# A change to a kernel

A Trainium2 kernel in Tile. Each change is traced through the code before it is run; then its result is given, and at the end why.

## The inputs

From the reference program:

~~~python
D_MODEL = 4096
BATCH = 1
SEQ = 256
DEPTH = 1
DEC_BATCH = 8
DEC_SEQ = 1
PAST_LEN = 2048
PAGE_SIZE = 128
D_MIX = D_MODEL
A_WIDTH = D_MIX // 4
A_HEADS = 8
A_HEAD_DIM = A_WIDTH // A_HEADS
A_PATTERNS = ((128, 1), (512, 4), (2048, 16))
A_WIN_MAX = 2048
B_WIDTH = D_MIX // 4
B_POOLS = (2, 4, 8, 16)
B_GROUPS = 4
B_GROUP_W = B_WIDTH // B_GROUPS
B_BUF = 15
C_WIDTH = D_MIX // 2
C_HEADS = 16
C_HEAD_DIM = C_WIDTH // C_HEADS
C_CONV = 4
C_CHUNK = 64
IN_SPLITS = (A_WIDTH, A_WIDTH, A_WIDTH, A_WIDTH, B_WIDTH, B_WIDTH,
             C_WIDTH, C_WIDTH, C_WIDTH, C_WIDTH, C_HEADS, C_HEADS)
D_IN = 4 * A_WIDTH + 2 * B_WIDTH + 4 * C_WIDTH + 2 * C_HEADS
RMS_EPS = 1e-6
kernel_name = 'hybrid_dilated_pool_gdn_step'
_drawn_inputs = setup_inputs
def setup_inputs(seed: int = 0) -> dict:
    key = jax.random.key(seed)
    ks = jax.random.split(key, 18)
    f32 = jnp.float32
    a_buf = min(A_WIN_MAX, PAST_LEN)
    def nrm(k, shape, scale=1.0):
        return jax.random.normal(k, shape, f32) * scale
    return {
        'x_prompt': nrm(ks[0], (BATCH, SEQ, D_MODEL)),
        'x_sample': nrm(ks[1], (DEC_BATCH, DEC_SEQ, D_MODEL)),
        'cache_win_k': nrm(ks[2], (DEPTH, DEC_BATCH, a_buf, A_HEADS, A_HEAD_DIM)),
        'cache_win_v': nrm(ks[3], (DEPTH, DEC_BATCH, a_buf, A_HEADS, A_HEAD_DIM)),
        'state_pool': nrm(ks[4], (DEPTH, DEC_BATCH, B_BUF, B_WIDTH)),
        'state_conv': nrm(ks[5], (DEPTH, DEC_BATCH, C_CONV - 1, 3 * C_WIDTH)),
        'state_delta': nrm(ks[6], (DEPTH, DEC_BATCH, C_HEADS, C_HEAD_DIM, C_HEAD_DIM), 0.1),
        'norm_w': 1.0 + nrm(ks[7], (DEPTH, D_MODEL), 0.02),
        'w_in': nrm(ks[8], (DEPTH, D_MODEL, D_IN), D_MODEL ** -0.5),
        'conv_w': nrm(ks[9], (DEPTH, C_CONV, 3 * C_WIDTH), C_CONV ** -0.5),
        'a_log': jnp.log(jax.random.uniform(ks[10], (DEPTH, C_HEADS), f32, 1.0, 16.0)),
        'dt_bias': nrm(ks[11], (DEPTH, C_HEADS), 0.1),
        'delta_norm_w': 1.0 + nrm(ks[12], (DEPTH, C_HEAD_DIM), 0.02),
        'pool_w': nrm(ks[13], (DEPTH, B_GROUPS, B_GROUP_W, B_GROUP_W), B_GROUP_W ** -0.5),
        'pool_scale': 1.0 + nrm(ks[14], (DEPTH, B_WIDTH), 0.02),
        'w_out': nrm(ks[15], (DEPTH, D_MIX, D_MODEL), D_MIX ** -0.5),
        'final_norm_w': 1.0 + nrm(ks[16], (D_MODEL,), 0.02),
    }
def setup_inputs(seed=0):
    import zlib
    import numpy as np
    out = dict(_drawn_inputs(seed))
    spreads = {}
    factors = {}
    for name, (base, spread) in spreads.items():
        noise = np.random.default_rng([zlib.crc32(name.encode()), seed]).standard_normal(out[name].shape)
        drawn = base * np.exp(spread * noise) if base else spread * noise
        out[name] = jnp.asarray(drawn.astype(out[name].dtype))
    for name, factor in factors.items():
        out[name] = (out[name] * factor).astype(out[name].dtype)
    return out
~~~

## The kernel

This version passes the check below. Parts that the changes do not touch are left out, as marked.

~~~python
import numpy as np
import concourse.bass as bass
import concourse.tile as tile
from concourse import mybir
F32 = mybir.dt.float32
F32R = mybir.dt.float32r
AF = mybir.ActivationFunctionType
ALU = mybir.AluOpType
AX = mybir.AxisListType
P = 128
NP = 256
NB = 8
NT = NP + NB
NK = 32
KC = 8
NCH = NK // KC
AH, CH = 8, 16
# ... lines 18 to 20 left out
N_IN = 113
N_OUT = 32
NEG = -1.0e30
def tile_plan():
    plan = [("ab", 0)] + [("k", h) for h in range(CH)]
# ... lines 26 to 34 left out
class Seg:
    def __init__(self, ap, size):
        self.ap, self.free, self.open, self.size = ap, [(0, size)], True, size
    def take(self, o, n):
        i = next(i for i, f in enumerate(self.free) if f[0] == o)
        size = self.free.pop(i)[1]
# ... lines 41 to 50 left out
        self.free = out
    def empty(self):
        return self.free == [(0, self.size)]
# ... lines 54 to 60 left out
        self.eng, self.fixed, self.each, self.pointer, self.used = eng, fixed, each, pointer, 0.0
# ... lines 62 to 72 left out
class Builder:
    def __init__(self, nc, tc, d, pools):
        self.nc, self.tc, self.d = nc, tc, d
        self.pool, self.r1p, self.xp, self.psp, self.drp = pools
        self.gens, self.evacs = [], []
        self.done = set()
# ... lines 79 to 91 stand in the diff
        self.r1 = [self.r1p.tile([P, 2, NT], F32, tag=f"r1_{h}", name=f"xr{h}") for h in range(CH)]
        arena = self.pool.tile([P, ARENA], F32, name="arena")
# ... lines 94 to 99 stand in the diff
        for s in self.segs:
            if s.open:
                for o, size in s.free:
                    if size >= n and (best is None or size < best[0]):
                        best = (size, s, o)
        if best is None:
            return None
        _, s, o = best
        s.take(o, n)
        return Buf(s, o, n)
    def get(self, n):
        while True:
            b = self.try_alloc(n)
            if b is not None:
                return b
            yield
# ... lines 116 to 128 left out
    def now(self, n):
        b = self.try_alloc(n)
        assert b is not None, ("no room", n)
        return b
    def rel(self, *bufs):
        if self.later:
            self.later.append(lambda: self.rel(*bufs))
            return
        for b in bufs:
            assert b.live
            b.live = False
            b.seg.release(b.off, b.n)
    def bank(self):
        while not self.banks:
            yield
        return self.banks.pop(0)
    def relb(self, *bs):
        if self.later:
            self.later.append(lambda: self.relb(*bs))
            return
# ... lines 149 to 154 stand in the diff
            yield
    def mm(self, out, lhsT, rhs, start=True, stop=True):
        self.later.append(lambda: self.t.matmul(out, lhsT=lhsT, rhs=rhs, start=start, stop=stop))
# ... lines 158 to 160 left out
    def flush(self):
        todo, self.later = self.later, []
        for f in todo:
            f()
    def tt(self, out, a, b, op):
        self.v.tensor_tensor(out=out, in0=a, in1=b, op=op)
    def ts(self, out, a, s1, op0, s2=None, op1=None):
        if op1 is None:
            self.v.tensor_scalar(out=out, in0=a, scalar1=s1, scalar2=None, op0=op0)
        else:
            self.v.tensor_scalar(out=out, in0=a, scalar1=s1, scalar2=s2, op0=op0, op1=op1)
    def stt(self, out, a, s, b, op0, op1, accum=None):
        kw = {} if accum is None else {"accum_out": accum}
        self.v.scalar_tensor_tensor(out=out, in0=a, scalar=s, in1=b, op0=op0, op1=op1, **kw)
    def act(self, out, in_, func, **kw):
        self.s.activation(out=out, in_=in_, func=func, **kw)
# ... lines 177 to 187 left out
        self.ones = take(128)
        self.rstd = take(NT)
        self.nw = take(NK)
        self.fnw = take(NK)
# ... lines 192 to 195 left out
        self.half = take(2)
# ... lines 197 to 200 left out
        self.al = take(2)
# ... lines 202 to 213 left out
    def late_const(self):
# ... lines 215 to 219 left out
        self.cst = [self.now(192) for _ in range(2)]
# ... lines 221 to 224 left out
        for i in range(2):
            g.dma_start(out=self.cst[i].ap, in_=d["scT"][:, i * 192:(i + 1) * 192])
        g.dma_start(out=self.cmask.ap, in_=d["cmask"])
        c = [self.cols.ap[:, i * 32:(i + 1) * 32] for i in range(10)]
        self.gc, self.bt, self.eg, self.neg, self.sse, self.bk2, self.rk, self.kdc, self.gL, self.egl = c
# ... lines 230 to 267 stand in the diff
        which, b, part = j // 128, (j // 16) % 8, j % 16
        n = 2047 * 1024 // 16
        src = self.d["ck" if which == 0 else "cv"][b].rearrange("s c -> (s c)")
        dst = self.d["o_wk" if which == 0 else "o_wv"][b].rearrange("s c -> (s c)")
        self.sy.dma_start(
            out=dst[part * n:(part + 1) * n].rearrange("(r c) -> r c", r=16),
            in_=src[1024 + part * n:1024 + (part + 1) * n].rearrange("(r c) -> r c", r=16),
        )
# ... lines 276 to 309 stand in the diff
        self.act(self.XH[:, k, :], x, AF.Copy, scale=w)
        self.stt(self.XL[:, k, :], x, w, self.XH[:, k, :].bitcast(F32), ALU.mult, ALU.subtract)
    def square_x(self, q):
        if q == 0:
            self.ssum = [self.now(NT), self.now(NT)]
        sq = self.now(4 * NT)
        a = sq.ap.rearrange("p (k n) -> p k n", k=4)
        for i in range(2):
            self.act(a[:, 2 * i:2 * i + 2], self.r1[2 * q + i], AF.Square)
        if q == 0:
            self.v.tensor_reduce(out=self.ssum[0].ap, in_=a.rearrange("p k n -> p n k"), axis=AX.X, op=ALU.add)
        else:
            t = self.now(NT)
            self.v.tensor_reduce(out=t.ap, in_=a.rearrange("p k n -> p n k"), axis=AX.X, op=ALU.add)
            self.tt(self.ssum[q % 2].ap, self.ssum[(q - 1) % 2].ap, t.ap, ALU.add)
            self.rel(t)
        self.rel(sq)
    def x_norm(self):
# ... lines 328 to 333 stand in the diff
    def norm_from(self, ps, out):
        self.act(out, ps, AF.Sqrt, scale=1.0 / (NK * P), bias=self.eps)
        self.v.reciprocal(out=out, in_=out)
# ... lines 337 to 350 stand in the diff
        self.stt(z.ap, th.ap, 1.0, z.ap, ALU.add, ALU.mult)
        self.rel(th)
# ... lines 353 to 357 left out
    def ev_conv(self, kind, h, ps):
        ct = {"q": 0, "k": 16, "v": 32}[kind] + h
        oi = h if kind == "k" else 16 + 2 * h + (kind == "v")
        ci, cj = divmod(oi, 8)
        cst, cstage = self.cst[ci % 2].ap, self.cstage[ci % 2].ap
        e, cb, tb = yield from self.get_all(292, 288, 288)
        z = None
        if kind != "k":
            z = yield from self.get(NT)
# ... lines 367 to 369 left out
        self.g.tensor_copy(out=st[:, :, 0:3],
# ... lines 371 to 383 stand in the diff
        for j in range(1, 4):
            self.stt(c, ext[:, j:j + 288], self.cw[:, ct * 4 + j:ct * 4 + j + 1], c, ALU.mult, ALU.add)
        self.rel(e)
# ... lines 387 to 408 left out
    def ev_ab(self, ps):
        ab = self.now(NT)
# ... lines 411 to 430 stand in the diff
        yield
        one = yield from self.get(128)
        self.v.memset(one.ap, 1.0)
        for t in range(2):
            self.v.tensor_tensor_scan(out=a[0:CH, t * P:(t + 1) * P], data0=one.ap[0:CH],
# ... lines 436 to 439 left out
        self.s_gc = self.drp.tile([CH, NP], F32, name="s_gc")
        self.s_eb = self.drp.tile([2, CH, NB], F32, name="s_eb")
        self.sy.dma_start(out=self.s_gc, in_=a[0:CH, 0:NP])
        self.sy.dma_start(out=self.s_eb[0], in_=a[0:CH, NP:NT])
        self.sy.dma_start(out=self.s_eb[1], in_=a[32:48, NP:NT])
# ... lines 445 to 453 left out
        self.rel(ab)
        self.done.add("gates")
        yield
        self.act(self.eg, self.gc, AF.Exp)
        yield
# ... lines 459 to 465 stand in the diff
            self.stt(D.ap[:, w], gcb.ap[:, w], self.gc[:, 2 * h + t:2 * h + t + 1], self.cmask.ap,
                     ALU.subtract, ALU.min)
        self.act(D.ap, D.ap, AF.Exp)
    def kk(self, h):
# ... lines 470 to 476 stand in the diff
        for t in range(2):
            k = kt[:, t * P:(t + 1) * P]
            self.mm(b[:, t * P:(t + 1) * P], k, k)
        c = slice(2 * h, 2 * h + 2)
        self.g.tensor_copy(out=self.gL[:, c], in_=gcb.ap[:, P - 1::P])
# ... lines 482 to 518 left out
    def invert(self):
# ... lines 520 to 547 left out
        for hb in range(4):
            self.start(self.assemble(hb))
        yield
    def assemble(self, hb):
# ... lines 552 to 555 left out
        c0 = 8 * hb
# ... lines 557 to 571 left out
        self.s.copy(out=xt[96:128], in_=b[96:128, 0:256])
# ... lines 573 to 628 left out
    def sample_worker(self):
        yield from self.wait("stab", *[("E", h) for h in range(CH)])
        bufs = yield from self.get_all(512, 512, 512, 512, 8)
        while self.sample_next < 2 * CH:
            i = self.sample_next
            self.sample_next += 1
            yield from self.sample(i // 2, i % 2, *bufs)
# ... lines 636 to 641 stand in the diff
        E = [kt[:, NT + t * P:NT + (t + 1) * P] for t in range(2)]
# ... lines 643 to 658 left out
        self.mm(b[:, 0:P], E[0], R.ap[:, w[0]])
        for t in range(2):
            self.mm(bq[:, w[t]], kt[:, w[t]], q.ap[:, w[t]])
            self.tr(bq[:, NP + t * P:NP + (t + 1) * P], q.ap[:, w[t]])
# ... lines 663 to 668 stand in the diff
        yield
        self.s.copy(out=S.ap[:, w[0]], in_=b[:, 0:P])
        self.relb(b)
        for t in range(2):
            self.stt(D.ap[:, w[t]], bq[:, w[t]], col(self.bk2, t), D.ap[:, w[t]], ALU.mult, ALU.mult)
# ... lines 674 to 686 left out
        self.s.copy(out=Y.ap[:, w[1]], in_=b[:, 0:P])
# ... lines 688 to 694 left out
        self.sy.dma_start(out=self.d["o_dp"][h], in_=S.ap[:, w[1]])
# ... lines 696 to 725 left out
    def put_mix(self, mt, base, m, c0, c1):
        hi, lo = mt[:, base + c0:base + c1], mt[:, base + NT + c0:base + NT + c1]
        self.s.copy(out=hi, in_=m.ap[:, c0:c1])
        yield
        self.tt(lo, m.ap[:, c0:c1], hi.bitcast(F32), ALU.subtract)
        yield
    def sample_tab(self):
# ... lines 733 to 740 stand in the diff
                         in_=self.kall.rearrange("d (h b) -> d h b", b=NB // 2))
        yield
        b = yield from self.bank()
        self.mm(b[:, 0:1], sqb.ap, self.ones[:, 0:1])
# ... lines 745 to 759 left out
        self.s.copy(out=self.stab.ap, in_=b[:, 0:384])
        self.relb(b)
        self.rel(cb)
        self.done.add("stab")
        yield
# ... lines 765 to 777 stand in the diff
        junk = [jk.ap[:, i * P:(i + 1) * P] for i in range(4)]
        c0 = h * NB + f * n
        hs = slice(c0, c0 + n)
        eg, a1, a2 = (self.stab.ap[:, i * P + c0:i * P + c0 + n] for i in range(3))
# ... lines 782 to 795 left out
        self.sy.dma_start(out=self.d["o_ds"][h, :, f * 512:(f + 1) * 512], in_=Sb.ap)
# ... lines 797 to 802 left out
    def sample_end(self):
# ... lines 804 to 819 left out
        yield from self.wait(*[("g", h) for h in range(CH)])
# ... lines 821 to 854 left out
        self.s.copy(out=vt.ap, in_=b2[:, 0:NP])
# ... lines 856 to 870 left out
        self.s.copy(out=pt.ap, in_=b[:, 0:384])
# ... lines 872 to 890 left out
        self.s.copy(out=t[:, 0:NT], in_=m.ap)
# ... lines 892 to 894 left out
    def attn_s(self, h, rep):
# ... lines 896 to 899 left out
        loads = [("kg", i) for i in range(4)] + [("vg", i) for i in range(4)]
        here = []
        def ahead(n):
            while loads and len(here) < n:
                t = free.pop() if free else self.try_alloc(5 * P)
# ... lines 905 to 919 stand in the diff
        self.rel(rep)
# ... lines 921 to 942 stand in the diff
        self.v.tensor_reduce(out=s.ap[:, 21:22], in_=sc, axis=AX.X, op=ALU.max)
# ... lines 944 to 952 left out
        self.mm(b[:, 0:1], mrow[0:1, 0:128], self.ones[0:1, 0:1])
        yield
        self.act(s.ap[:, 22:23], b[:, 0:1], AF.Copy, scale=-SCALE)
        self.relb(b)
# ... lines 957 to 974 stand in the diff
        self.tt(junk[2], junk[2], junk[3], ALU.add)
        self.tt(junk[0], junk[0], junk[1], ALU.add)
        self.tt(junk[0], junk[0], junk[2], ALU.add)
        b = yield from self.bank()
        self.mm(b[:, 0:NB], junk[0], self.ssel)
# ... lines 980 to 986 left out
        self.tt(g.ap[:, NP:NT], s.ap[:, 32:40], g.ap[:, NP:NT], ALU.mult)
        self.rel(jk, s)
        self.nas_run -= 1
        self.have(CH + h, g)
        yield
# ... lines 992 to 998 stand in the diff
        g = t // 2
        w = 2 << g
# ... lines 1001 to 1007 stand in the diff
            nb = (n0, n1)[lv % 2]
            self.tt(nb.ap[:, sh:], cur[:, sh:], cur[:, :NP - sh], ALU.add)
            self.s.copy(out=nb.ap[:, 0:sh], in_=cur[:, 0:sh])
            cur = nb.ap
# ... lines 1012 to 1019 left out
        self.stt(p.ap[:, NP:NT], s8, 1.0 / w, u.ap[:, NP:NT], ALU.mult, ALU.subtract)
        self.rel(n0, n1, f, sp, u)
        self.pu[t] = p
        self.done.add(("pu", t))
        yield
# ... lines 1025 to 1031 stand in the diff
            b = yield from self.bank()
            for ct in range(2):
                self.mm(b[:, 0:NT], pw.ap[:, ct * 256 + dt * P:ct * 256 + (dt + 1) * P], self.pu[2 * g + ct].ap,
# ... lines 1035 to 1038 left out
        for dt in range(2):
# ... lines 1040 to 1043 left out
            self.relb(bs[dt])
            self.have(CH + AH + t, m)
            yield
    def ev_y(self, m, ps):
# ... lines 1048 to 1090 stand in the diff
            v0, s0 = self.v.used, self.s.used
            try:
                next(g)
            except StopIteration:
                (self.evacs if g in self.evacs else self.gens).remove(g)
            cost = (self.v.used - v0, self.s.used - s0)
            self.guess[key] = tuple(max(x, y) for x, y in zip(cost, self.guess.get(key, (0.0, 0.0))))
            for i in range(2):
                self.credit[i] -= cost[i]
            if g in self.gens and max(cost) > .05:
# ... lines 1101 to 1107 stand in the diff
        kind, i = self.plan[m]
        if kind == "ab":
            self.start(self.ev_ab(ps), True)
        elif kind in ("q", "k", "v"):
# ... lines 1112 to 1117 left out
        elif kind in ("g", "ga", "gb"):
# ... lines 1119 to 1139 left out
                if i % 2:
                    self.start(self.pool_g(i // 2))
# ... lines 1142 to 1180 stand in the diff
                    self.start(self.a_tab())
                    self.sy.dma_start(out=self.d["o_po"], in_=self.d["sp"][:, 1:, :])
                    self.sy.dma_start(out=self.d["o_co"], in_=self.d["sc"][:, 1:, :])
                self.step()
            if m >= N_IN:
                if m == N_IN and c == 0:
                    self.mix2 = self.xp.tile([P, CH, 2 * NT], F32R, tag="xl", name="mix2")
# ... lines 1188 to 1194 left out
                guard = 0
                while not all(k in self.mix for k in range(c * KC, (c + 1) * KC)) or (c < 2 and "C" not in self.done):
# ... lines 1197 to 1202 stand in the diff
                    guard += 1
                    assert guard < 400, (sorted(self.mix), self.done)
# ... lines 1205 to 1239 stand in the diff
CAP = (1.5, 1.6)
def build_kernel(nc, tc, d):
    with tc.manual_schedule():
        with tc.tile_pool(name="pool", bufs=1) as pool, tc.tile_pool(name="r1p", bufs=1) as r1p, \
                tc.tile_pool(name="xp", bufs=1) as xp, \
                tc.tile_pool(name="psp", bufs=1, space=bass.MemoryType.PSUM) as psp, \
                tc.tile_pool(name="drp", bufs=1, space=bass.MemoryType.DRAM) as drp:
# ... lines 1247 to 1252 left out
def _constants():
# ... lines 1254 to 1267 left out
    sc = np.zeros((NB, 16, 21), np.float32)
# ... lines 1269 to 1281 left out
    return np.concatenate([np.arange(16, 32), np.stack([np.arange(16), np.arange(32, 48)], axis=1).ravel()])
def _rows():
    return np.concatenate([np.arange(1920, 2048), np.arange(1536, 1920, 4), np.arange(0, 1536, 16)])
def _layouts(inp):
    f = {k: np.asarray(v) for k, v in inp.items()}
    a = _constants()
# ... lines 1288 to 1303 stand in the diff
    a["nw"] = f["norm_w"][0].reshape(NK, P).T
    a["fnw"] = f["final_norm_w"].reshape(NK, P).T
    a["cw"] = f["conv_w"][0].reshape(4, 48, P).transpose(2, 1, 0).reshape(P, 192)
    a["al"] = np.stack([f["a_log"][0], f["dt_bias"][0]], axis=1)
# ... lines 1308 to 1311 left out
    for n, src in (("kg", "cache_win_k"), ("vg", "cache_win_v")):
# ... lines 1313 to 1352 left out
~~~

## The check

Each version is built for the chip and then run in the instruction-level simulator with its race detector on. The run must end, and the outputs must be finite and agree with the reference within bounds. A version can fail by a data race, a semaphore race, a deadlock, NaN or inf, wrong values, a read of memory that it has not written, or a refusal by the build. The simulator fills memory that was never written with NaN and refuses most reads of bytes that still belong to an earlier tile. Tile gives a tile its slot at its first write; tiles of one tag take their slots in the order in which the code first writes them, while other ready work may be reordered; a deadlock over slots is found when the kernel is built. The race detector takes semaphore waits and drains, with what follows from them, as order. Queue order serves between TensorE's matmuls and transposes, except in the row-tile case below; on another engine it does not order a compute instruction's write after an earlier compute instruction's read, whatever the distance. It also counts as data races, when nothing orders them, two engines on one PSUM bank and 32-partition quadrant, reads included; two matmuls from different row tiles of one tiling mode into one bank and quadrant; and two Pool instructions in which different Q7 cores both read or both write the same 16 partitions, the cores being counted from each operand's start partition. A wait on an engine's compute instruction covers its earlier compute instructions. Most reads of SBUF or PSUM bytes last written under another tensor's name are refused, padding included.

## Change 1, to the kernel above

~~~diff
--- before.py
+++ after.py
@@ -79,13 +79,15 @@
         self.v = Meter(nc.vector, .07, .00104, .06)
         self.s = Meter(nc.scalar, .2, .00083, .09)
         self.g, self.t, self.sy = nc.gpsimd, nc.tensor, nc.sync
+        self.ld = (nc.sync, nc.scalar, nc.gpsimd)[LDQ]
         self.guess = {}
         self.later = []
         self.credit = [0.0, 0.0]
+        self.tick = 0
     def setup_space(self):
         n = self.n = {}
-        self.H = [self.pool.tile([P, KC * 128], F32R, name=f"wh{i}") for i in range(3)]
-        self.L = [self.pool.tile([P, KC * 128], F32R, name=f"wl{i}") for i in range(3)]
+        self.H = [self.pool.tile([P, KC * 128], F32R, name=f"wh{i}") for i in range(HB)]
+        self.L = [self.pool.tile([P, KC * 128], F32R, name=f"wl{i}") for i in range(HB)]
         self.raw = [self.pool.tile([P, 2 * KC * 128], F32, name=f"raw{i}") for i in range(3)]
         self.XH = self.xp.tile([P, NK, NT], F32R, tag="xh", name="xh")
         self.XL = self.xp.tile([P, NK, NT], F32R, tag="xl", name="xl")
@@ -94,6 +96,8 @@
         self.segs = [Seg(arena, ARENA)]
         self.main_ps = [self.psp.tile([P, 512], F32, name=f"mps{i}") for i in range(3)]
         self.banks = [self.psp.tile([P, 512], F32, name=f"sps{i}") for i in range(5)]
+        self.first_ps = self.main_ps + self.banks[:4]
+        self.banks = self.banks[4:]
         self.mix = {}
     def try_alloc(self, n):
         best = None
@@ -149,6 +153,9 @@
         self.banks.extend(bs)
     def wait(self, *flags):
         while not all(f in self.done for f in flags):
+            yield
+    def due(self, slot):
+        while self.tick < slot + DMA_WAIT:
             yield
     def pause(self, n):
         for _ in range(n):
@@ -230,38 +237,56 @@
     def setup_stream(self):
         self.chunks = []
         self.loads = []
-        groups = [[0, 1, 2]] + [[m] for m in range(3, N_IN)]
-        groups += [[N_IN, N_IN + 1, N_IN + 2]] + [[m] for m in range(N_IN + 3, N_IN + N_OUT)]
-        for gr in groups:
-            if len(gr) > 1:
-                for c in range(NCH):
-                    for m in gr:
-                        self.loads.append((m, c * KC, KC, len(self.chunks)))
-                        self.chunks.append((m, c, len(self.loads) - 1, 0))
+        def add(m, k0, nk, chunk):
+            i = len(self.loads)
+            for j in range(0, nk, chunk):
+                self.chunks.append((m, k0 + j, chunk, i, j))
+            if m < FIRST:
+                place, frees = (i // 2 % 3, i % 2), i - 6
             else:
-                m = gr[0]
-                for half in range(NCH // 2):
-                    self.loads.append((m, 2 * half * KC, 2 * KC, len(self.chunks) + 1))
-                    for j in range(2):
-                        self.chunks.append((m, 2 * half + j, len(self.loads) - 1, j))
+                full = i - self.n_first
+                place, frees = (full % 3, 0), (i - 3 if full >= 3 else self.n_first - 5 + 2 * full)
+            self.loads.append((m, k0, nk, len(self.chunks) - 1, place, frees))
+        for k0, nk in ((0, 4), (4, 4), (8, 8), (16, 8), (24, 8)):
+            for m in range(FIRST):
+                add(m, k0, nk, nk)
+        self.n_first = len(self.loads)
+        self.first_chunks = len(self.chunks)
+        for m in range(FIRST, N_IN):
+            for k0 in range(0, NK, 2 * KC):
+                add(m, k0, 2 * KC, KC)
+        for k0 in range(0, NK, KC):
+            for m in range(N_IN, N_IN + 3):
+                add(m, k0, KC, KC)
+        for m in range(N_IN + 3, N_IN + N_OUT):
+            for k0 in range(0, NK, 2 * KC):
+                add(m, k0, 2 * KC, KC)
         self.next_load = 0
+        self.freed_load = -1
         self.next_copy = 0
         self.n_copy = 256
         self.owed = 0.0
-    def emit_load(self):
-        i = self.next_load
-        if i >= len(self.loads):
-            return
-        self.next_load += 1
-        m, k0, nk, _ = self.loads[i]
-        src = self.d["win"][m] if m < N_IN else self.d["wout"][m - N_IN]
-        self.sy.dma_start(out=self.raw[i % 3][:, :nk * 128], in_=src[:, k0 * 128:(k0 + nk) * 128])
-        if i >= 12:
-            phase = next(x for x, last in enumerate(PHASES) if m < last)
-            self.owed += SHARE[phase] * nk / (2 * KC)
-            while self.owed >= 1.0 and self.next_copy < self.n_copy:
-                self.owed -= 1.0
-                self.emit_copy()
+    def load_place(self, i):
+        slot, half = self.loads[i][4]
+        return self.raw[slot][:, half * KC * 128:]
+    def emit_loads(self, limit=None):
+        while self.next_load < len(self.loads) and self.loads[self.next_load][5] <= self.freed_load:
+            if limit is not None and self.next_load >= limit:
+                return
+            i = self.next_load
+            self.next_load += 1
+            m, k0, nk = self.loads[i][:3]
+            if m == 0:
+                src, w = self.d["wab"], 64
+            else:
+                src, w = (self.d["win"][m - 1] if m < N_IN else self.d["wout"][m - N_IN]), 128
+            self.sy.dma_start(out=self.load_place(i)[:, :nk * w], in_=src[:, k0 * w:(k0 + nk) * w])
+            if i >= self.n_first:
+                phase = next(x for x, last in enumerate(PHASES) if m < last)
+                self.owed += SHARE[phase] * nk / (2 * KC)
+                while self.owed >= 1.0 and self.next_copy < self.n_copy:
+                    self.owed -= 1.0
+                    self.emit_copy()
     def emit_copy(self):
         j = self.next_copy
         self.next_copy += 1
@@ -276,34 +301,52 @@
     def emit_split(self, n):
         if n >= len(self.chunks):
             return
-        m, c, li, j = self.chunks[n]
-        raw = self.raw[li % 3][:, j * KC * 128:(j + 1) * KC * 128]
-        h, l = self.H[n % 3], self.L[n % 3]
+        m, _, nk, li, j = self.chunks[n]
+        h, l = self.H[n % HB], self.L[n % HB]
+        if m == 0:
+            raw = self.load_place(li)[:, j * 64:(j + nk) * 64].rearrange("p (k c) -> p k c", c=64)
+            hl = h[:, :nk * 128].rearrange("p (k c) -> p k c", c=128)
+            h, l = hl[:, :, 0:64], hl[:, :, 64:128]
+        else:
+            raw = self.load_place(li)[:, j * 128:(j + nk) * 128]
+            h, l = h[:, :nk * 128], l[:, :nk * 128]
         self.s.copy(out=h, in_=raw)
         self.v.tensor_tensor(out=l, in0=raw, in1=h.bitcast(F32), op=ALU.subtract)
         if self.loads[li][3] == n:
-            self.emit_load()
+            self.freed_load = li
+            self.emit_loads()
     def rhs(self, m, k):
         if m < N_IN:
             return self.XH[:, k, :], self.XL[:, k, :]
         t = self.mix[k]
         return t[:, 0:NT], t[:, NT:2 * NT]
+    def main_bank(self, m):
+        if m < 7:
+            return self.first_ps[m], None
+        return self.main_ps[m % 3], (m - 7 + 1 if m < 9 else 0 if m == 9 else m - 3)
     def emit_main(self, n):
-        m, c, _, _ = self.chunks[n]
-        ps = self.main_ps[m % 3][:, :NT]
-        h, l = self.H[n % 3], self.L[n % 3]
-        for i in range(KC):
-            k = c * KC + i
+        m, k0, nk, _, _ = self.chunks[n]
+        ps = self.main_bank(m)[0][:, :NT]
+        h, l = self.H[n % HB], self.L[n % HB]
+        for i in range(nk):
+            k = k0 + i
             if i == PE_AT:
                 self.flush()
             xh, xl = self.rhs(m, k)
             w = slice(i * 128, (i + 1) * 128)
+            if m == 0:
+                last = k == NK - 1
+                if last:
+                    self.t.matmul(ps[0:64], lhsT=h[:, i * 128:i * 128 + 64], rhs=xl, start=False, stop=False)
+                self.t.matmul(ps, lhsT=h[:, w], rhs=xh, start=(k == 0), stop=last)
+                if not last:
+                    self.t.matmul(ps[0:64], lhsT=h[:, i * 128:i * 128 + 64], rhs=xl, start=False, stop=False)
+                continue
             self.t.matmul(ps, lhsT=h[:, w], rhs=xh, start=(k == 0), stop=False)
             self.t.matmul(ps, lhsT=h[:, w], rhs=xl, start=False, stop=False)
             self.t.matmul(ps, lhsT=l[:, w], rhs=xh, start=False, stop=(k == NK - 1))
-    def load_x(self, r):
-        for h in range(4 * r, 4 * r + 4):
-            self.sy.dma_start(out=self.r1[h], in_=self.d["xT"][:, 2 * h:2 * h + 2, :])
+    def load_x(self, h):
+        self.sy.dma_start(out=self.r1[h], in_=self.d["xT"][:, 2 * h:2 * h + 2, :])
     def split_x(self, k):
         x = self.r1[k // 2][:, k % 2, :]
         w = self.nw[:, k:k + 1]
@@ -328,6 +371,7 @@
         b = self.banks.pop(0)
         self.mm(b[:, :NT], self.ones, self.ssum[1].ap)
         self.flush()
+        self.credit = [-3.0, -2.0]
         self.norm_from(b[:, :NT], self.rstd)
         self.relb(b)
         self.rel(*self.ssum)
@@ -337,14 +381,14 @@
     def ev_plain(self, kind, i, ps):
         z = yield from self.get(NT)
         self.tt(z.ap, ps, self.rstd, ALU.mult)
-        self.emptied += 1
+        self.empt.add(self.owner[id(ps)])
         self.z[kind, i] = z
         self.done.add((kind, i))
         yield
     def ev_gate(self, kind, i, ps):
         z, th = yield from self.get_all(NT, NT)
         self.stt(z.ap, ps, 0.5, self.rstd, ALU.mult, ALU.mult)
-        self.emptied += 1
+        self.empt.add(self.owner[id(ps)])
         yield
         self.act(th.ap, z.ap, AF.Tanh)
         yield
@@ -371,13 +415,13 @@
                            in_=cst[:, cj * 24:(cj + 1) * 24].rearrange("p (b j) -> p b j", j=3))
         self.tt(ext[:, 3:259], ps[:, 0:NP], self.rstd[:, 0:NP], ALU.mult)
         self.tt(st[:, :, 3], ps[:, NP:NT], self.rstd[:, NP:NT], ALU.mult)
-        self.emptied += 1
+        self.empt.add(self.owner[id(ps)])
         self.g.tensor_copy(out=cstage[:, cj * 11:cj * 11 + 3], in_=ext[:, 256:259])
         self.g.tensor_copy(out=cstage[:, cj * 11 + 3:cj * 11 + 11], in_=st[:, :, 3])
         if cj == 7:
             self.sy.dma_start(out=self.d["o_cv"][:, ci * 88:(ci + 1) * 88], in_=cstage)
             if ci + 2 < 6:
-                self.sy.dma_start(out=cst, in_=self.d["scT"][:, (ci + 2) * 192:(ci + 3) * 192])
+                self.ld.dma_start(out=cst, in_=self.d["scT"][:, (ci + 2) * 192:(ci + 3) * 192])
         yield
         c = cb.ap
         self.act(c, ext[:, 0:288], AF.Copy, scale=self.cw[:, ct * 4:ct * 4 + 1])
@@ -411,20 +455,24 @@
         wk = self.now(3 * NT)
         a = ab.ap
         x, w, e = (wk.ap[0:CH, i * NT:(i + 1) * NT] for i in range(3))
-        self.g.memset(a, 0.0)
         al = self.al
-        self.act(al[0:CH, 0:1], al[0:CH, 0:1], AF.Exp)
-        self.ts(al[0:CH, 0:1], al[0:CH, 0:1], -1.0, ALU.mult)
-        self.tt(x, ps[0:CH], self.rstd[0:CH], ALU.mult)
-        self.tt(a[32:48], ps[32:48], self.rstd[32:48], ALU.mult)
-        self.emptied += 1
-        yield
+        self.s.copy(out=a[0:64], in_=ps[64:128])
+        self.tt(a[0:64], a[0:64], ps[0:64], ALU.add)
+        self.tt(x, a[0:CH], self.rstd[0:CH], ALU.mult)
+        self.tt(a[32:48], a[32:48], self.rstd[32:48], ALU.mult)
+        self.empt.add(self.owner[id(ps)])
         self.ts(x, x, al[0:CH, 1:2], ALU.add)
         self.stt(w, x, -1.0, x, ALU.mult, ALU.max)
+        yield
+        self.act(al[0:CH, 0:1], al[0:CH, 0:1], AF.Exp)
         self.act(a[32:48], a[32:48], AF.Tanh, scale=0.5)
         self.act(e, w, AF.Exp, scale=-1.0)
+        self.s.used += 1.3
+        yield
         self.act(e, e, AF.Ln, bias=1.0)
-        yield
+        self.s.used += 2.6
+        yield
+        self.ts(al[0:CH, 0:1], al[0:CH, 0:1], -1.0, ALU.mult)
         self.ts(a[32:48], a[32:48], 0.5, ALU.mult, 0.5, ALU.add)
         self.stt(x, x, 0.0, e, ALU.max, ALU.add)
         self.ts(x, x, al[0:CH, 0:1], ALU.mult)
@@ -459,7 +507,7 @@
         self.ts(self.neg, self.eg, -1.0, ALU.mult)
         yield
     def load_decay(self, h, gcb):
-        self.sy.dma_start(out=gcb.ap, in_=self.s_gc[h:h + 1, :].to_broadcast([P, NP]))
+        self.ld.dma_start(out=gcb.ap, in_=self.s_gc[h:h + 1, :].to_broadcast([P, NP]))
     def decay(self, h, gcb, D):
         for t in range(2):
             w = slice(t * P, (t + 1) * P)
@@ -470,7 +518,7 @@
         yield from self.wait("gates")
         gcb, D = yield from self.get_all(NP, NP)
         self.load_decay(h, gcb)
-        yield from self.pause(DMA_WAIT)
+        yield from self.due(self.tick)
         self.decay(h, gcb, D)
         kt = self.kt[h]
         b = yield from self.bank()
@@ -636,6 +684,7 @@
         self.rel(*bufs)
     def delta(self, h, R, kd, D, o, S, X, sq):
         self.load_decay(h, X)
+        asked = self.tick
         yield from self.wait(("q", h), ("v", h), ("E", h))
         kt = self.kt[h]
         q, v = self.z["q", h], self.z["v", h]
@@ -663,6 +712,7 @@
         yield
         self.s.copy(out=Y.ap[:, w[0]], in_=b[:, 0:P])
         self.relb(b)
+        yield from self.due(asked)
         self.decay(h, X, D)
         b = yield from self.bank()
         self.mm(b[:, 0:P], kd.ap[:, w[0]], Y.ap[:, w[0]])
@@ -733,8 +783,8 @@
         sqb, cb = yield from self.get_all(128, 16)
         self.tt(sqb.ap, self.kall, self.kall, ALU.mult)
         c = cb.ap
-        self.sy.dma_start(out=c[:, 0:1], in_=self.s_eb[0].rearrange("h b -> (h b)").unsqueeze(1))
-        self.sy.dma_start(out=c[:, 1:2], in_=self.s_eb[1].rearrange("h b -> (h b)").unsqueeze(1))
+        self.ld.dma_start(out=c[:, 0:1], in_=self.s_eb[0].rearrange("h b -> (h b)").unsqueeze(1))
+        self.ld.dma_start(out=c[:, 1:2], in_=self.s_eb[1].rearrange("h b -> (h b)").unsqueeze(1))
         self.s_k = self.drp.tile([CH, 2, P, NB // 2], F32, name="s_k")
         self.s_q = self.drp.tile([CH, 2, P, NB // 2], F32, name="s_q")
         self.sy.dma_start(out=self.s_k.rearrange("h f d b -> d (h f) b"),
@@ -765,13 +815,13 @@
     def sample(self, h, f, Sb, kb, qb, jk, sm):
         yield from self.wait(("q", h), ("v", h))
         n = NB // 2
-        self.sy.dma_start(out=Sb.ap, in_=self.d["sdT"][h, :, f * 512:(f + 1) * 512])
-        self.sy.dma_start(out=kb.ap, in_=self.s_k[h, f:f + 1].rearrange("f d b -> f (d b)").to_broadcast([P, 512]))
+        self.ld.dma_start(out=Sb.ap, in_=self.d["sdT"][h, :, f * 512:(f + 1) * 512])
+        self.ld.dma_start(out=kb.ap, in_=self.s_k[h, f:f + 1].rearrange("f d b -> f (d b)").to_broadcast([P, 512]))
         if f == 0:
             self.sy.dma_start(out=self.s_q[h].rearrange("f d b -> d f b"),
                              in_=self.qall[:, h * NB:(h + 1) * NB].rearrange("d (f b) -> d f b", f=2))
-        self.sy.dma_start(out=qb.ap, in_=self.s_q[h, f:f + 1].rearrange("f d b -> f (d b)").to_broadcast([P, 512]))
-        yield from self.pause(DMA_WAIT)
+        self.ld.dma_start(out=qb.ap, in_=self.s_q[h, f:f + 1].rearrange("f d b -> f (d b)").to_broadcast([P, 512]))
+        yield from self.due(self.tick)
         S = Sb.ap.rearrange("p (b k) -> p b k", b=n)
         k = kb.ap.rearrange("p (k b) -> p b k", b=n)
         q = qb.ap.rearrange("p (k b) -> p b k", b=n)
@@ -905,15 +955,15 @@
                 if t is None:
                     return
                 name, i = loads.pop(0)
-                self.sy.dma_start(out=t.ap, in_=self.d[name][h, :, i * 5 * P:(i + 1) * 5 * P])
-                here.append(t)
+                self.ld.dma_start(out=t.ap, in_=self.d[name][h, :, i * 5 * P:(i + 1) * 5 * P])
+                here.append((t, self.tick))
         qkv, s, jk, t0 = yield from self.get_all(384, 184, 512, 5 * P)
         free = [t0]
-        ahead(2)
+        ahead(AHEAD)
         b = yield from self.bank()
         for i in range(3):
             self.tr(b[:, i * P:(i + 1) * P], rep.ap[:, i * P:(i + 1) * P])
-        ahead(2)
+        ahead(AHEAD)
         yield
         self.s.copy(out=qkv.ap, in_=b[:, 0:384])
         self.relb(b)
@@ -921,22 +971,22 @@
         for name, i in (("o_wk", 1), ("o_wv", 2)):
             self.sy.dma_start(out=self.d[name][:, 2047, h * P:(h + 1) * P],
                              in_=qkv.ap[0:P:16, i * P:(i + 1) * P])
-        ahead(2)
+        ahead(AHEAD)
         yield
         junk = [jk.ap[:, i * P:(i + 1) * P] for i in range(4)]
         qr, kr, vr = (qkv.ap[:, i * P:(i + 1) * P] for i in range(3))
         sc = s.ap[:, 0:21]
         mrow = s.ap[:, 48:184]
         for c in range(4):
-            while not here:
-                ahead(2)
+            while not here or self.tick < here[0][1] + DMA_WAIT:
+                ahead(AHEAD)
                 yield
             for j in range(5):
                 r = 5 * c + j
-                self.stt(junk[r % 4], here[0].ap[:, j * P:(j + 1) * P], 1.0, qr, ALU.mult, ALU.mult,
+                self.stt(junk[r % 4], here[0][0].ap[:, j * P:(j + 1) * P], 1.0, qr, ALU.mult, ALU.mult,
                          accum=sc[:, r:r + 1])
-            free.append(here.pop(0))
-            ahead(2)
+            free.append(here.pop(0)[0])
+            ahead(AHEAD)
             yield
         self.stt(junk[0], kr, 1.0, qr, ALU.mult, ALU.mult, accum=sc[:, 20:21])
         self.tt(sc, sc, self.sbias, ALU.add)
@@ -957,18 +1007,18 @@
         self.act(sc, sc, AF.Exp, scale=SCALE, bias=s.ap[:, 22:23], accum_out=s.ap[:, 23:24])
         yield
         for c in range(4):
-            while not here:
-                ahead(2)
+            while not here or self.tick < here[0][1] + DMA_WAIT:
+                ahead(AHEAD)
                 yield
             for j in range(5):
                 r = 5 * c + j
-                src, p = here[0].ap[:, j * P:(j + 1) * P], sc[:, r:r + 1]
+                src, p = here[0][0].ap[:, j * P:(j + 1) * P], sc[:, r:r + 1]
                 if r < 4:
                     self.ts(junk[r], src, p, ALU.mult)
                 else:
                     self.stt(junk[r % 4], src, p, junk[r % 4], ALU.mult, ALU.add)
-            free.append(here.pop(0))
-            ahead(2)
+            free.append(here.pop(0)[0])
+            ahead(AHEAD)
             yield
         self.stt(junk[0], vr, sc[:, 20:21], junk[0], ALU.mult, ALU.add)
         self.rel(qkv, *free)
@@ -992,7 +1042,7 @@
     def a_tab(self):
         yield from self.wait(("g", 13))
         self.abias = yield from self.get(384)
-        self.sy.dma_start(out=self.abias.ap, in_=self.d["abias"])
+        self.ld.dma_start(out=self.abias.ap, in_=self.d["abias"])
         yield from self.pause(2)
         self.done.add("atab")
     def pool_u(self, t):
@@ -1001,7 +1051,7 @@
         u = self.z["u", t]
         self.sy.dma_start(out=self.d["o_u"][t], in_=u.ap)
         sp, p, f, n0, n1 = yield from self.get_all(120, NT, 32, NP, NP)
-        self.sy.dma_start(out=sp.ap, in_=self.d["spT"][:, t * 120:(t + 1) * 120])
+        self.ld.dma_start(out=sp.ap, in_=self.d["spT"][:, t * 120:(t + 1) * 120])
         cur = u.ap[:, 0:NP]
         for lv in range(g + 1):
             sh = 1 << lv
@@ -1025,7 +1075,7 @@
     def pool_g(self, g):
         yield from self.wait(("u", 2 * g + 1))
         pw = yield from self.get(512)
-        self.sy.dma_start(out=pw.ap, in_=self.d["pw"][:, g * 512:(g + 1) * 512])
+        self.ld.dma_start(out=pw.ap, in_=self.d["pw"][:, g * 512:(g + 1) * 512])
         yield from self.wait(("pu", 2 * g), ("pu", 2 * g + 1))
         bs = []
         for dt in range(2):
@@ -1048,43 +1098,55 @@
         if m == 0:
             self.y = self.xp.tile([P, NK, NT], F32, tag="xh", name="y")
             self.acc = [self.now(NT), self.now(NT)]
+            self.last = self.now(NT)
         y = self.y[:, m, :]
         self.tt(y, ps, self.xr[m // 4 % 2].ap[:, m % 4 * NT:(m % 4 + 1) * NT], ALU.add)
-        self.emptied += 1
-        yield
-        sq = yield from self.get(NT)
-        self.act(sq.ap if m else self.acc[0].ap, y, AF.Square)
-        yield
-        if m:
+        self.empt.add(self.owner[id(ps)])
+        yield
+        if m == N_OUT - 1:
+            self.act(self.last.ap, y, AF.Square)
+        elif m == 0:
+            self.act(self.acc[0].ap, y, AF.Square)
+        else:
+            sq = yield from self.get(NT)
+            self.act(sq.ap, y, AF.Square)
+        self.act(y, y, AF.Copy, scale=self.fnw[:, m:m + 1])
+        yield
+        if 0 < m < N_OUT - 1:
             self.tt(self.acc[m % 2].ap, self.acc[(m - 1) % 2].ap, sq.ap, ALU.add)
-        self.rel(sq)
+            self.rel(sq)
         if m % 4 == 3 and m + 5 < N_OUT:
             self.load_res(m // 4 + 2)
         yield
     def load_res(self, i):
-        self.sy.dma_start(out=self.xr[i % 2].ap.rearrange("p (k n) -> p k n", k=4),
+        self.ld.dma_start(out=self.xr[i % 2].ap.rearrange("p (k n) -> p k n", k=4),
                           in_=self.d["xT"][:, 4 * i:4 * i + 4, :])
+    def finish_early(self):
+        self.nb = self.banks.pop(0)
+        self.mm(self.nb[:, :NT], self.ones, self.acc[(N_OUT - 2) % 2].ap, True, False)
+        self.act(self.half[:, 1:2], self.half[:, 1:2], AF.Sqrt)
     def finish(self):
-        b = self.banks.pop(0)
-        self.mm(b[:, :NT], self.ones, self.acc[(N_OUT - 1) % 2].ap)
+        self.mm(self.nb[:, :NT], self.ones, self.last.ap, False, True)
         self.flush()
         rs = self.now(NT)
-        self.norm_from(b[:, :NT], rs.ap)
-        for q in range(8):
-            for i in range(4):
-                m = 4 * q + i
-                self.stt(self.y[:, m, :], self.y[:, m, :], self.fnw[:, m:m + 1], rs.ap, ALU.mult, ALU.mult)
-            self.sy.dma_start(out=self.d["o_y"][:, 4 * q:4 * q + 4, :], in_=self.y[:, 4 * q:4 * q + 4, :])
+        self.norm_from(self.nb[:, :NT], rs.ap)
+        m = 0
+        for n in (1, 2, 3, 4, 4, 4, 5, 5, 4):
+            y = self.y[:, m:m + n, :]
+            self.tt(y, y, rs.ap.unsqueeze(1).to_broadcast([P, n, NT]), ALU.mult)
+            self.sy.dma_start(out=self.d["o_y"][:, m:m + n, :], in_=y)
+            m += n
     def start(self, g, front=False):
         (self.evacs if front else self.gens).append(g)
     def step(self, free=False):
+        self.tick += 1
         for i in range(2):
             self.credit[i] = min(self.credit[i] + RATE[i], CAP[i])
         ran = []
         for g in self.evacs + self.gens:
             key = (g.gi_code, g.gi_frame.f_lineno, g.gi_yieldfrom and g.gi_yieldfrom.gi_frame
                    and g.gi_yieldfrom.gi_frame.f_lineno)
-            need = self.guess.get(key, (0.0, 0.0))
+            need = self.guess.get(key, GUESS)
             if not free and any(need[i] > max(self.credit[i], 0.0) and need[i] > .05
                                 and self.credit[i] < CAP[i] - .01 for i in range(2)):
                 continue
@@ -1101,7 +1163,15 @@
                 ran.append(g)
         self.gens = [g for g in self.gens if g not in ran] + ran
     def tile_done(self, m):
-        ps = self.main_ps[m % 3][:, :NT]
+        ps = self.main_bank(m)[0][:, :NT]
+        self.owner[id(ps)] = m
+        self.keep.append(ps)
+        if 3 <= m < 7:
+            def give():
+                while m not in self.empt:
+                    yield
+                self.relb(self.first_ps[m])
+            self.start(give())
         if m >= N_IN:
             self.start(self.ev_y(m - N_IN, ps), True)
             return
@@ -1142,39 +1212,45 @@
     def build(self):
         self.plan = tile_plan()
         self.z, self.kt, self.pu, self.mixf, self.parts = {}, {}, {}, {}, {}
-        self.nkk = self.ndelta = self.nsample = self.ndone = self.delta_next = self.sample_next = self.emptied = self.forced = self.nattn = self.nadone = self.nas_run = self.ndrun = 0
+        self.nkk = self.ndelta = self.nsample = self.ndone = self.delta_next = self.sample_next = self.forced = self.nattn = self.nadone = self.nas_run = self.ndrun = 0
+        self.owner, self.empt, self.keep = {}, set(), []
         self.setup_space()
         self.setup_const()
         self.setup_stream()
+        self.act(self.half[:, 1:2], self.half[:, 1:2], AF.Copy)
         self.load_x(0)
-        for _ in range(3):
-            self.emit_load()
+        self.emit_loads(1)
         self.load_x(1)
-        for k in range(KC):
-            self.split_x(k)
-            if k == 1:
-                self.emit_split(0)
-            if k == 4:
-                self.emit_split(1)
+        self.emit_loads(3)
+        self.load_x(2)
+        self.emit_loads(4)
+        self.load_x(3)
+        self.emit_loads()
+        self.split_x(0)
+        self.split_x(1)
+        self.emit_split(0)
+        self.split_x(2)
+        self.split_x(3)
+        self.emit_split(1)
+        if HB > 3:
+            self.emit_split(2)
+        next_k, next_q, next_x = 4, 0, 4
         for n in range(len(self.chunks)):
             self.slot = n
-            m, c, _, _ = self.chunks[n]
-            if n < 12:
-                r, i = divmod(n, 3)
-                if r < 3:
-                    if i == 2 and r < 2:
-                        self.load_x(r + 2)
-                    for k in range((3, 3, 2)[i]):
-                        self.split_x((r + 1) * KC + 3 * i + k)
-                if n >= 3:
-                    r, i = (n - 3) // 3, (n - 3) % 3
-                    if i < 2:
-                        self.square_x(2 * r + i)
-                if n == 11:
-                    self.square_x(6)
-                    self.square_x(7)
+            m, c = self.chunks[n][0], self.chunks[n][1] // KC
+            if n < self.first_chunks:
+                r, i = divmod(n, FIRST)
+                for _ in range(X_LOADS[r][i]):
+                    self.load_x(next_x)
+                    next_x += 1
+                for _ in range(X_SPLITS[r][i]):
+                    self.split_x(next_k)
+                    next_k += 1
+                for _ in range(X_SQUARES[r][i]):
+                    self.square_x(next_q)
+                    next_q += 1
             else:
-                if n == 12:
+                if n == self.first_chunks:
                     self.x_norm()
                     self.late_const()
                     self.dg = self.now(1024)
@@ -1197,6 +1273,7 @@
                     for k in sorted(self.mixf):
                         self.split_mix(k)
                         del self.mixf[k]
+                    self.flush()
                     self.step(True)
                     self.flush()
                     self.forced += 1
@@ -1205,35 +1282,57 @@
                 if m == N_IN and c == 3:
                     guard = 0
                     while self.evacs or self.gens:
+                        self.flush()
                         self.step(True)
                         self.flush()
                         self.forced += 1
                         guard += 1
                         assert guard < 400
-            if c == 0:
+            before = self.main_bank(m)[1]
+            if c == 0 and before is not None:
                 guard = 0
-                while self.emptied < m - 2:
+                while before not in self.empt:
+                    self.flush()
                     self.step(True)
                     self.flush()
                     self.forced += 1
                     guard += 1
-                    assert guard < 400, '\n'.join(str((g.gi_code.co_name,g.gi_frame.f_lineno,g.gi_frame.f_locals.get('h',g.gi_frame.f_locals.get('hb')),g.gi_yieldfrom and g.gi_yieldfrom.gi_code.co_name)) for g in self.gens)+str((self.slot,self.plan[m] if m<113 else m,len(self.banks)))+str([(q.size,q.open,q.free) for q in self.segs])
+                    assert guard < 400
+            if n == len(self.chunks) - 1:
+                guard = 0
+                while self.evacs or self.gens or self.later:
+                    self.flush()
+                    self.step(True)
+                    self.flush()
+                    guard += 1
+                    assert guard < 400
+                self.finish_early()
             self.emit_main(n)
             if c == NCH - 1:
                 self.tile_done(m)
-            self.emit_split(n + 2)
+            self.emit_split(n + HB - 1)
         while self.next_copy < self.n_copy:
             self.emit_copy()
         guard = 0
         while self.evacs or self.gens or self.later:
+            self.flush()
             self.step(True)
             self.flush()
             guard += 1
             assert guard < 400
         self.finish()
+_SHAPES = dict(win=(112, P, 4096), wab=(P, 2048))
 ARENA = 13824
-DMA_WAIT = 3
+DMA_WAIT = 4
+LDQ = 0
+AHEAD = 2
+GUESS = (0.5, 0.4)
 PE_AT = 7
+HB = 3
+FIRST = 6
+X_LOADS = ((1, 1, 1, 1, 0, 0), (1, 1, 1, 1, 0, 0), (1, 1, 1, 1, 0, 0), (0,) * 6, (0,) * 6)
+X_SPLITS = ((1, 1, 1, 1, 0, 0), (2, 2, 2, 1, 1, 0), (2, 2, 2, 1, 1, 0), (2, 2, 2, 1, 1, 0), (0,) * 6)
+X_SQUARES = ((0,) * 6, (0,) * 6, (0, 0, 0, 0, 1, 1), (0, 0, 0, 1, 1, 0), (1, 1, 1, 1, 0, 0))
 PHASES = (17, 65, 97, 113, 143, 145)
 SHARE = (1.4, 0.6, 0.5, 1.0, 1.5, 0.0)
 RATE = (1.45, 1.5)
@@ -1288,16 +1387,18 @@
     x = np.concatenate([f["x_prompt"][0], f["x_sample"][:, 0]], axis=0)
     a["xT"] = x.T.reshape(NK, P, NT).transpose(1, 0, 2)
     w = f["w_in"][0]
-    win = np.zeros((N_IN, P, NK, P), np.float32)
+    win = np.empty((N_IN - 1, P, NK, P), np.float32)
     wr = w.reshape(NK, P, -1).transpose(1, 0, 2)
     for m, (kind, i) in enumerate(tile_plan()):
         if kind == "ab":
-            win[m, :, :, 0:16] = wr[:, :, 14336:14352]
-            win[m, :, :, 32:48] = wr[:, :, 14352:14368]
+            wab = np.zeros((P, NK, 64), np.float32)
+            wab[:, :, 0:16] = wr[:, :, 14336:14352]
+            wab[:, :, 32:48] = wr[:, :, 14352:14368]
         else:
             c0 = COL0[kind] + i * P
-            win[m] = wr[:, :, c0:c0 + P]
-    a["win"] = win.reshape(N_IN, P, NK * P)
+            win[m - 1] = wr[:, :, c0:c0 + P]
+    a["wab"] = wab.reshape(P, NK * 64)
+    a["win"] = win.reshape(N_IN - 1, P, NK * P)
     wo = f["w_out"][0].reshape(NK, P, N_OUT, P)
     order = np.concatenate([np.arange(16, 32), np.arange(0, 8), np.arange(8, 16)])
     a["wout"] = wo[order].transpose(2, 1, 0, 3).reshape(N_OUT, P, NK * P)
~~~

### Trace

1. Hunks in order.
- `__init__`: `ld` is `nc.sync` (`LDQ = 0`); adds `tick`.
- `setup_space`: `H`, `L` stay 3 tiles; `first_ps` takes 7 PSUM banks, `banks` keeps 1.
- `due`: a wait on `tick` while the kernel is traced.
- `setup_stream`, `emit_loads`, `load_place`: half-slot loads in `raw`, new input `wab`.
- `emit_split`, `main_bank`, `emit_main`, `load_x`: packed tile 0, new bank map.
- `x_norm`: credits only.
- `ev_plain`, `ev_gate`, `ev_conv`: `empt` replaces `emptied`.
- `ev_ab`: memset of `a` removed, PSUM halves added.
- `load_decay` to `pool_g`: `sy` renamed `ld`, `pause` becomes `due`.
- `ev_y`, `finish_early`, `finish`: `last`, early `fnw` scale, bank `nb`, `half[:, 1:2]`.
- `step`, `tile_done`: `GUESS`, `owner`, `give`.
- `build`, constants, `_SHAPES`, `_layouts`: new prologue; `win` has 112 tiles.

2. Can a load overwrite unsplit `raw`? There are 5 × 6 = 30 first loads. Load 0 goes to (0,0), load 5 to (2,1), load 6 to (0,0) with `frees` 0, so i and i−6 share a place. A half holds 1024 columns and `nk * w` is at most 1024. Load 30 fills slot 0, last held by loads 24 and 25, and `frees` is 30−5 = 25. Load 31 gives 27 and load 32 gives 29, matching 26/27 and 28/29. From load 33 on `frees` is i−3. `self.freed_load = li` is set after the load's last split is emitted, which closes the question.

3. Is each load emitted before its split? The prologue emits loads 0 to 5 before its first split. Load 30 leaves at split 25 and is first read at split 30. Load 33 leaves at split 31 and is read at split 36. `emit_split(n + 2)` writes `H[(n+2) % 3]`, whose last reader, main n−1, is already emitted.

4. Is x ready? `r1[0..3]` load in the prologue, 4..7 in row 0, 8..11 in row 1, 12..15 in row 2. Splits k 4..7 (row 0) read `r1[2..3]`, k 8..15 read 4..7, k 16..23 read 8..11, k 24..31 (row 3) read 12..15. Each range is split one row before its matmuls: row 4 starts at n = 24 and k = 31 is split at n = 22. Squares run at n = 16, 17, 21, 22, 24..27, eight in all, and q = 7 writes `ssum[1]`, which `x_norm` reads.

5. Tile 0 arithmetic. Each k block of `H` holds the high part in columns 0:64 and the low part in 64:128. `matmul(ps, lhsT=h[:, w], rhs=xh, start=(k == 0))` covers all four quadrants. The Trainium skill, page "PSUM — Partial Sum Buffer", states that a first matmul clears the written-bits of the bank on the quadrants it writes and that later ones add where the bit is set. So `ps[0:64]` collects hi·xh + hi·xl and `ps[64:128]` collects lo·xh. At k = 31 the 64-wide matmul precedes the one with `stop`. Both shapes contract over 128 rows, so no second row tile is involved. On a float32r matmul with 64 output partitions the Trainium skill does not say whether the build takes it; this stays an open risk.

6. Bank map. Tiles 0..6 use `first_ps[0..6]` with no predecessor. m = 7 takes `main_ps[1]` after tile 1, m = 8 `main_ps[2]` after 2, m = 9 `main_ps[0]` after 0, m = 10 `main_ps[1]` after 7, m = 113 `main_ps[2]` after 110, m = 144 `main_ps[0]` after 141. `while before not in self.empt` holds each first matmul until the readers are emitted. `give` returns banks 3..6 only once `m in self.empt`. `x_norm` pops the one spare bank at n = 30 while tile 6 writes another. `self.keep.append(ps)` keeps the ids distinct. Rows with k0 = 0 and 4 both give c = 0, harmless with `before` None; c = 3 occurs once per tile.

7. `ev_ab` and PSUM. ScalarE reads `ps[64:128]` and VectorE reads `ps[0:64]`: different quadrants, and the add also depends on the copy through `a[0:64]`. The add has one PSUM input. The SBUF pairs `a[0:CH]`, `rstd[0:CH]` and `a[32:48]`, `rstd[32:48]` start on equal partitions. The copy moves partitions 64 to 0, both quadrant starts. The sum is hi·xh + hi·xl + lo·xh, as before. `al[:, 0:1]` still receives Exp, then −1, then its use.

8. Does the removed memset leave a read uncovered? Partitions 0:64 of `a` are now all written; rows 16:32 and 48:64 are zero because `wab` is zero there. Partitions 64:128 have no writer in the printed lines. The printed reads are `a[0:64]`, `a[0:CH]` and `a[32:48]`, inside the written range. Lines 436 to 439 and 445 to 453 are left out. No printed access waited on the memset alone.

9. `half[:, 1:2]`. A Copy at the start and a Sqrt at the end read and write it in place. Its writer and value stand in left-out lines of `setup_const`; no printed line reads the result.

10. Tail. m = 0 squares into `acc[0]`; m = 1..30 add alternately, and m = 30 lands in `acc[0]`, which is `(N_OUT - 2) % 2`. m = 31 squares into `last`. `finish_early` runs at the last chunk after the drain loop, so `ev_y(30)` is complete. Its matmul waits in `later` and is flushed at `i == PE_AT` into `nb`, a bank apart from `main_ps[0]`, so its start clears no bits of the main group. `finish` adds `last` with `False, True`. On ScalarE the Square reads `y` and the next instruction writes `y`; queue order does not cover that, and the order comes from Tile's tracking of the tile `y`, both accesses being plain ones on it. The norm uses the unscaled `y`. The blocks sum to 1+2+3+4+4+4+5+5+4 = 32.

11. Progress while tracing. `tick` rises in every `step`, so the condition in `due` is met after at most 4 steps. With credits −3 and −2 the first steps skip everything; by n = 34 the forced loop runs with `free` set. `ev_ab` is first in `evacs`, so its two `now` calls precede the `get_all` of the k tiles. The queue for `ld` is unchanged.

12. Inputs. `wab` is 32 × 64 = 2048 columns, and the last load reads 1536:2048. `win[m - 1]` reaches 111 of 112. `_SHAPES` agrees with both; the lines that declare `d` are left out.

13. Weighing. No fault follows from the printed lines: the loads, banks, indices and sums close. The riskiest new access is the reuse of `raw` slot 0 by load 30 over two half loads, closed by `self.n_first - 5 + 2 * full`. Possible faults remain, ranked by when they would be met: a refusal over the declaration of `wab`, the 64-wide float32r matmul or a `now` without room; then a read of `a[64:128]` or `half[:, 1:2]` unwritten. None is certain, so the version is expected to pass.

Verdict before the run: it passes the check (chance of passing: 58 in 100).

### Result

The version passed the check.

## Why change 1 passed

A near version read memory that it had not written, or went out of bounds:

~~~text
RuntimeError: Attempt to read data for psum tensor sps0_102 (id: 4) accessed memory that's partially uninitialized
~~~

From that version to this one:

~~~diff
--- before.py
+++ after.py
@@ -1274,4 +1274,5 @@
                         self.split_mix(k)
                         del self.mixf[k]
+                    self.flush()
                     self.step(True)
                     self.flush()
@@ -1282,4 +1283,5 @@
                     guard = 0
                     while self.evacs or self.gens:
+                        self.flush()
                         self.step(True)
                         self.flush()
@@ -1291,4 +1293,5 @@
                 guard = 0
                 while before not in self.empt:
+                    self.flush()
                     self.step(True)
                     self.flush()
@@ -1299,4 +1302,5 @@
                 guard = 0
                 while self.evacs or self.gens or self.later:
+                    self.flush()
                     self.step(True)
                     self.flush()
@@ -1312,4 +1316,5 @@
         guard = 0
         while self.evacs or self.gens or self.later:
+            self.flush()
             self.step(True)
             self.flush()
~~~

The weak place is the deferred matmul. `mm` only appends to `self.later`; the instruction is emitted at `flush`, which `emit_main` calls at `i == PE_AT`. A generator queues a matmul, yields, then reads the bank, as `delta` and `attn_s` do in printed lines. The rule comes from the code: a `flush` must stand between the step that queues and the step that reads.

In `build` the ordinary `self.step()` is followed by the forced loops, and only then by `emit_main`. In the near version those loops called `self.step(True)` with no flush before it, so a generator could emit its PSUM read ahead of the matmul still in `later`. The added `self.flush()` before `self.step(True)` emits the matmul first.

The message fits: `sps0` is `first_ps[3]`, whose main matmuls write only `[:, :NT]`, 264 of 512 columns, and `give` then hands it to `banks`. A wider read ahead of its matmul meets a partly unwritten tile. The message names no reader; the loop is likely `while before not in self.empt`, the first forced one that the run can reach.

The starting kernel also lacked the leading flush. Its printed lines show no guard; likely its loop was not entered with such a matmul pending, whereas `self.credit = [-3.0, -2.0]` and `GUESS` now delay evacuation (not run).

On a chip. No chip run of this version is shown, and a pass in the simulator leaves that open.

The trace in hindsight. Steps 2 to 6 (load reuse 25, 27, 29; split and square timing; bank map) carried the forecast, and their numbers recount. The trace missed the risk that the near version shows: step 1 did not list the added `self.flush()` lines, step 11 checked the forced loop only for progress, and step 10 followed `later` only for `nb`. Steps 8, 9 and 12 rested on left-out lines. The pass settles, for the build and the simulator only, the 64-wide float32r matmul, the `wab` declaration, room for `now`, and the doubts over `a[64:128]` and `half[:, 1:2]`.

To carry over. Where a builder defers matmuls to a list and a change alters when generators are stepped, check every path with two consecutive steps for a flush between the step that queues a matmul and the step that reads its PSUM bank.
